# A change to a kernel

A Trainium2 kernel in Tile. Each change is traced through the code before it is run; then its result is given, and at the end why.

## The inputs

From the reference program:

~~~python
D_MODEL = 1024
BATCH = 1
SEQ = 256
DEPTH = 2
N_A = DEPTH // 2
N_B = DEPTH - N_A
N_META = 16
POOL_WINDOWS = (2, 4, 8, 16)
N_POOL_GROUPS = len(POOL_WINDOWS)
POOL_GROUP_DIM = D_MODEL // N_POOL_GROUPS
MAX_WINDOW = max(POOL_WINDOWS)
N_HEADS = 8
QK_NOPE_DIM = 128
QK_ROPE_DIM = 64
V_HEAD_DIM = 128
Q_LORA_RANK = 384
KV_LORA_RANK = 256
ROPE_THETA = 10000.0
ATTN_SCALE = (QK_NOPE_DIM + QK_ROPE_DIM) ** -0.5
Q_BLOCK = 128
N_EXPERT_GROUPS = 4
EXPERTS_PER_GROUP = 8
N_EXPERTS = N_EXPERT_GROUPS * EXPERTS_PER_GROUP
TOP_K_IN_GROUP = 2
D_EXPERT = 256
MOE_GROUP_ROWS = 256
RMS_EPS = 1e-6
NEG_INF = -1e30
D_FF = 2816
NORM_EPS = 1e-6
NSA_HEADS = 8
NSA_KV_HEADS = 2
NSA_GROUP = NSA_HEADS // NSA_KV_HEADS
NSA_HEAD_DIM = 64
CMP_BLOCK = 32
CMP_STRIDE = 16
SEL_BLOCK = 64
SEL_TOPK = 16
WINDOW = 512
FORCE_SCORE = 1e4
SSD_HEADS = 16
SSD_HEAD_DIM = 64
SSD_D_INNER = SSD_HEADS * SSD_HEAD_DIM
SSD_GROUPS = 2
SSD_STATE = 128
SSD_CONV = 4
SSD_CHUNK = 128
SSD_NORM_EPS = 1e-5
def setup_inputs(seed=0):
    out = dict(first_inputs(seed))
    for name, value in second_inputs(seed + 1).items():
        if name != "x":
            out[name + "_2"] = value
    return out
def setup_inputs(seed=0):
    import zlib
    import numpy as np
    out = dict(_drawn_inputs(seed))
    spreads = {}
    factors = {'b_q_norm': 3.362,
     'router_g_bias': 3.202,
     'a_cmp_pe_k_2': 191.128,
     'a_cmp_pe_v_2': 8.0,
     'c_w1_2': 8.0,
     'c_w2_2': 8.0,
     'c_ln_b_2': 5.739,
     'c_k_k_2': 7.438}
    for name, (base, spread) in spreads.items():
        noise = np.random.default_rng([zlib.crc32(name.encode()), seed]).standard_normal(out[name].shape)
        drawn = base * np.exp(spread * noise) if base else spread * noise
        out[name] = __import__('jax').numpy.asarray(drawn.astype(out[name].dtype))
    for name, factor in factors.items():
        out[name] = (out[name] * factor).astype(out[name].dtype)
    return out
~~~

## The kernel

This version passes the check below. Parts that the changes do not touch are left out, as marked.

~~~python
import math
from contextlib import ExitStack, contextmanager
from itertools import zip_longest
import numpy as np
import concourse.bass as bass
import concourse.tile as tile
from concourse import mybir
F32 = mybir.dt.float32
R32 = mybir.dt.float32r
BF16 = mybir.dt.bfloat16
I32 = mybir.dt.int32
AF = mybir.ActivationFunctionType
OP = mybir.AluOpType
AX = mybir.AxisListType
PSUM = bass.MemoryType.PSUM
P = 128
D = 1024
S = 256
# ... lines 19 to 61 left out
def tables():
    i = np.arange(P)
    inv = 10000.0 ** (-np.arange(0, 64, 2, dtype=np.float32) / np.float32(64))
# ... lines 65 to 82 left out
    same = (i[:, None] // 64) == (i[None, :] // 64)
# ... lines 84 to 189 left out
def setup(tc, st, I):
    c = Ctx()
    c.tc, c.nc, c.I = tc, tc.nc, I
    nc = c.nc
    c.cst = st.enter_context(tc.tile_pool(name="cst", bufs=1))
# ... lines 195 to 197 left out
    c.ones = c.cst.tile([P, P], F32, name="ones")
# ... lines 199 to 204 left out
    c.halves, c.half = [], 0
# ... lines 206 to 208 left out
def ring(c, n):
    with c.tc.tile_pool(name=f"ring{len(c.places)}", bufs=1) as p:
# ... lines 211 to 225 left out
def bank(c):
    c.n += 1
    c.turn += 1
    i = c.rot[c.turn % len(c.rot)]
    return c.ps.tile([P, 512], F32, tag=f"ps{i}", name=f"p{c.n}")
@contextmanager
def kept(c, n):
    rot, out = c.rot, []
    for i in rot[-n:]:
        def f(i=i):
            c.n += 1
            return c.ps.tile([P, 512], F32, tag=f"ps{i}", name=f"p{c.n}")
        out.append(f)
    c.rot = rot[:-n]
    yield out
    c.rot = rot
def weave(source, most):
    live, now, n = [], 0.0, 0
    while True:
# ... lines 245 to 253 left out
        now = max(now, e[0])
# ... lines 255 to 266 left out
def halves(c, n):
    with c.tc.tile_pool(name=f"hl{c.n}", bufs=1, side="right") as p:
# ... lines 269 to 279 left out
    c.last = [c.nc.scalar.activation(h[:, :n], w[:, o:o + n], AF.Copy),
              c.nc.vector.tensor_tensor(l[:, :n], w[:, o:o + n], h[:, :n], op=OP.subtract)]
# ... lines 282 to 289 left out
        self.c, self.name, self.K, self.nb, self.free = c, name, K, K * M, free
# ... lines 291 to 330 left out
    def first(self, outs, src, two=2):
# ... lines 332 to 395 left out
class Squares:
    def __init__(self, c, pool, K, name="sum"):
        self.c, self.pool, self.K, self.name, self.k = c, pool, K, name, 0
    def add(self, x, stay=False):
# ... lines 400 to 413 left out
    def done(self, pool, fill=None):
# ... lines 415 to 425 left out
def warm(c, n, after):
    b = bank(c)
    one = c.ones.bitcast(BF16)
    with c.tc.issue_after(after.ins):
        for _ in range(n):
# ... lines 431 to 433 left out
def parts(c, h, l, x, scale=None):
# ... lines 435 to 439 left out
        nc.scalar.activation(h, x, AF.Copy, scale=scale)
        nc.vector.scalar_tensor_tensor(l, x, scale, h, op0=OP.mult, op1=OP.subtract)
def pool_mixer(c, x, v):
    nc, tc = c.nc, c.tc
    tk = toks(L)
    with ExitStack() as st:
# ... lines 446 to 477 left out
        for m in range(KD):
            q = bank(c)
            for t, o, n in tk:
                r = min(144, L - o)
                b = t * 576 + m // 2 * r
                nc.tensor.matmul(q[:, o:o + r], z[:n, t, m * P:m * P + P], band[:n, b:b + r], start=t == 0, stop=t == 2,
                                 skip_group_check=True)
# ... lines 485 to 510 left out
class Route:
# ... lines 512 to 517 left out
    def chunk(self, k):
# ... lines 519 to 524 left out
        for t, o, n in self.tok:
            xk = x[:, k, o:o + n]
            nc.tensor.matmul(self.lg[:n, t], xk, c.wr[:, k], start=k == 0 and t == 0, stop=k == KD - 1,
                             skip_group_check=True)
# ... lines 529 to 535 left out
def moe(c, x, N, layer, gain, then=None, route=None):
# ... lines 537 to 539 left out
    with ExitStack() as st:
# ... lines 541 to 553 left out
        with ExitStack() as s2:
# ... lines 555 to 581 left out
            eight = lambda t: t.rearrange("p t (g e) -> p t g e", g=4)
# ... lines 583 to 593 left out
            def pair():
                em = q.tile([P, T, NE], F32, name="em")
                e = eight(lg[:, :, 4:])
                for i in range(2):
                    m = mx[:, i]
                    nc.vector.tensor_reduce(m, e, axis=AX.X, op=OP.max)
                    yield
                    nc.vector.tensor_tensor(eight(E[:, i]), e, m[:, :, :, None].to_broadcast([P, T, 4, 8]),
                                            op=OP.is_equal)
                    yield
                    w = E[:, i].rearrange("p t (g e) -> p (t g) e", g=4)
                    yield from first_of(c, q, w, w, 8, f"e{i}")
                    if i == 0:
                        nc.vector.scalar_tensor_tensor(eight(em), eight(E[:, 0]), -3.3e38, e, op0=OP.mult, op1=OP.add)
                        e = eight(em)
                        yield
# ... lines 610 to 615 left out
            pr = bank(c)
# ... lines 617 to 654 left out
        def experts(lp, weights=None):
            G = 256
            for gg in range(NG // 2):
# ... lines 658 to 669 left out
                for k in range(KD):
                    xT.append(lp.tile([P, G], F32, name="xT", bufs=XT))
                    pg = bank(c)
# ... lines 673 to 681 left out
                for g in (2 * gg, 2 * gg + 1):
                    so = g % 2 * P
                    po = bank(c)
# ... lines 685 to 698 left out
                    pt = bank(c)
# ... lines 700 to 705 left out
                    for nh in range(2):
                        py = bank(c)
# ... lines 708 to 722 left out
                    for k in range(KD):
                        pz = bank(c)
                        nc.tensor.matmul(pz[:, :N], y[k // 4][:, k % 4 * P:k % 4 * P + P], sc, start=True, stop=True)
                        nc.vector.tensor_tensor(x[:, k], x[:, k], pz[:, :N], op=OP.add)
        with tc.tile_pool(name="exp", bufs=1) as lp:
# ... lines 728 to 736 left out
        more = nc.values_load(nr[:1, :1], min_val=0, max_val=8)
        with tc.For_i(0, more, 1):
            with tc.tile_pool(name="exs", bufs=1) as lp:
# ... lines 740 to 744 left out
            with tc.tile_pool(name="exq", bufs=1) as lp:
# ... lines 746 to 753 left out
def rope(c, p, out, raw, N, o, rows=P, name="rp"):
    nc = c.nc
    pr = bank(c)
# ... lines 757 to 769 left out
def mla(c, x, v, d, dq):
    nc, tc = c.nc, c.tc
    H = 8
    scale = 192.0 ** -0.5
    with ExitStack() as st:
# ... lines 775 to 786 left out
        with tc.tile_pool(name="proj", bufs=1) as q:
            def two(x, gain, n):
# ... lines 789 to 840 left out
        with tc.tile_pool(name="att", bufs=1) as q:
# ... lines 842 to 872 left out
            def head(hd):
# ... lines 874 to 889 left out
                for b in range(2):
                    n = NM + P + b * P
                    qs = slice(b * P, b * P + P)
                    pt = bank(c)
# ... lines 894 to 901 left out
                po = bank(c)
# ... lines 903 to 985 left out
        self.g = p.tile([P, KD], F32, name="pg")
# ... lines 987 to 1000 left out
        t = p.tile([P, S], F32, name="pt", bufs=4)
# ... lines 1002 to 1037 left out
def ffn(c, x, prev, d, wdn, gpre, gpost, then=None):
    nc, tc = c.nc, c.tc
    with ExitStack() as st:
# ... lines 1041 to 1049 left out
        for m in range(NF):
            pg = bank(c)
# ... lines 1052 to 1056 left out
            elif m == 1:
                pg = pn
# ... lines 1059 to 1074 left out
def run(*gens):
    todo = list(gens)
# ... lines 1077 to 1079 left out
def nsa_ssd(c, x, prev, v, d, then=None):
    nc, tc = c.nc, c.tc
    with ExitStack() as st:
# ... lines 1083 to 1100 left out
        with ExitStack() as s1:
# ... lines 1102 to 1110 left out
            R = []
            kcv = {}
            def tokens(t, n, out):
                pt = bank(c)
# ... lines 1115 to 1147 left out
            def cols(a, b):
                late = None
                n = 0
                for m in range(a, b):
                    if m == 0:
                        two, one = bank(c), bank(c)
# ... lines 1154 to 1169 left out
            def compress(i):
# ... lines 1171 to 1175 left out
                nc.scalar.activation(kp[64:, 0, :S - 1], kc[:64, 1:], AF.Copy)
                nc.scalar.activation(kp[:64, 1], kc[64:], AF.Copy)
                nc.vector.tensor_copy(kp[64:, 1, :S - 1], kc[64:, 1:])
                bt = q.tile([P, 16, 2, 15], F32, name="bt")
                for h in range(2):
                    for u in range(2):
                        a = kp[:, h, 16 * u:16 * u + 240].rearrange("p (c w t) -> p w c t", w=8, t=2)[:, :, :, 0]
                        e = pe[:, i, 8 * u:8 * u + 8, None].to_broadcast([P, 8, 15])
# ... lines 1184 to 1196 left out
                po = bank(c)
                if i == 0:
                    for h in range(2):
                        nc.tensor.matmul(po[64 * h:64 * h + 64, :15], w2[:64, 0], hs[:64, 15 * h:15 * h + 15],
                                         start=True, stop=True)
                    nc.vector.tensor_copy(kcm[:, :15], po[:, :15])
                else:
                    for g in range(4):
                        for h in range(2):
                            nc.tensor.matmul(po[32 * g:32 * g + 15, 64 * h:64 * h + 64], hs[:64, 15 * h:15 * h + 15],
                                             w2[:64, 1], start=True, stop=True)
                    for g in range(4):
                        nc.vector.tensor_copy(vcm[32 * g:32 * g + 15], po[32 * g:32 * g + 15, :P])
                yield 1, 0
            def rest():
                yield from cols(21, 27)
                yield from compress(0)
                yield from compress(1)
                yield from cols(27, 31)
            run(cols(0, 21))
            with tc.tile_pool(name="ssd", bufs=1) as q2:
                run(*ssd(c, q2, xc, zs, gdt, v, mh[:, 4:], ml[:, 4:]), rest())
        with ExitStack() as s1:
            h = Normed(c, x, v["n03"], 1.0)
            s1.enter_context(halves(c, 1))
            q = s1.enter_context(tc.tile_pool(name="nsa", bufs=1))
            part = q.tile([P, KD, S], F32, name="part")
            def outer():
                d = Dense(c, "w_outs", 8, KD)
                for m in range(KD):
# ... lines 1227 to 1231 left out
                    nc.scalar.activation(part[:, m], ps, AF.Copy)
# ... lines 1233 to 1238 left out
def nsa(c, q, qf, kf, vt, gdt, kcm, vcm, oh, ol):
    nc = c.nc
    gt = q.tile([P, 2, 24], F32, name="gt")
    nc.scalar.activation(gt, gdt[:, :, :24], AF.Tanh, scale=0.5)
# ... lines 1243 to 1247 left out
    def compressed(b):
        pk = [bank(c), bank(c)]
        for h in range(8):
            rw = slice(64 * (h // 4), 64 * (h // 4) + 64)
# ... lines 1252 to 1257 left out
        for g in range(2):
            pv = pk[g][:, :64].rearrange("p (h n) -> p h n", h=4)[:, :, :15]
            nc.vector.scalar_tensor_tensor(sv[:, 4 * g:4 * g + 4], pv, 0.125,
                                           ca[:, b:b + 1, :15].to_broadcast([P, 4, 15]), op0=OP.mult, op1=OP.add)
        m = q.tile([P, 8], F32, name="cmx", bufs=2)
        nc.vector.tensor_reduce(m, sv, axis=AX.X, op=OP.max)
        nc.vector.tensor_tensor(sv, sv, m[:, :, None].to_broadcast([P, 8, 15]), op=OP.subtract)
        nc.scalar.activation(sv, sv, AF.Exp)
        nc.vector.tensor_tensor(sv, sv, cm[:, b:b + 1, :15].to_broadcast([P, 8, 15]), op=OP.mult)
        nc.vector.tensor_reduce(m, sv, axis=AX.X, op=OP.add)
# ... lines 1268 to 1270 left out
        nc.vector.tensor_tensor(sv, sv, m[:, :, None].to_broadcast([P, 8, 15]), op=OP.mult)
        yield 1.7, 4
        pt = bank(c)
        for g in range(2):
            nc.tensor.transpose(pt[:, g * P:g * P + P], s[:, 4 * g:4 * g + 4].rearrange("p h n -> p (h n)"), c.ident)
        nc.vector.tensor_copy(pcT[:, :, b * P:b * P + P], pt[:, :S].rearrange("p (g t) -> p g t", g=2))
        yield 0.3, 0
    def heads(i):
        pT, sc = {}, {}
        for kv in range(2):
            h = 4 * kv + i
            rw = slice(64 * kv, 64 * kv + 64)
            for b in range(2):
# ... lines 1284 to 1289 left out
                nc.vector.scalar_tensor_tensor(s, ps[:, :2 * n].rearrange("p (r n) -> p r n", r=2), 0.125,
                                               c.t["mask"][:, None, L - n:].to_broadcast([P, 2, n]), op0=OP.mult,
                                               op1=OP.add)
                m = q.tile([P, 4], F32, name="am", bufs=6)
                nc.vector.tensor_reduce(m[:, :2], s, axis=AX.X, op=OP.max, negate=True)
                for br in range(2):
                    nc.scalar.activation(s[:, br], s[:, br], AF.Exp, bias=m[:, br:br + 1],
# ... lines 1297 to 1304 left out
        for kv in range(2):
            t = pT[kv] = q.tile([P, 2, 2, S], F32, name="pT", bufs=3)
            for b in range(2):
                n = P * (b + 1)
                pt = bank(c)
                for br in range(2):
                    for u in range(b + 1):
                        o = (br * (b + 1) + u) * P
                        nc.tensor.transpose(pt[:, o:o + P], sc[kv, b][:, br, u * P:u * P + P], c.ident)
                nc.scalar.activation(t[:, :, :b + 1, b * P:b * P + P],
                                     pt[:, :2 * n].rearrange("p (r u t) -> p r u t", r=2, u=b + 1), AF.Copy)
                yield 0.2 + 0.2 * b, 0.3
        yield 0, 1
        po = bank(c)
        for kv in range(2):
            o = po[64 * kv:64 * kv + 64, :S]
            t = pT[kv]
            vs = slice(64 * kv, 64 * kv + 64)
# ... lines 1323 to 1325 left out
            rc = slice(32 * i, 32 * i + 15)
            nc.tensor.matmul(o, vcm[rc, vs], pcT[rc, kv], start=False, stop=True)
        parts(c, oh[:, i], ol[:, i], po[:, :S])
        yield 3.4, 0
    def first():
        yield from compressed(0)
        yield from compressed(1)
        yield from heads(0)
        yield from heads(2)
    def second():
        yield from heads(1)
        yield from heads(3)
    return first(), second()
SG, CE = 3, 2
def ssd(c, q, xc, zs, gdt, v, oh, ol):
# ... lines 1341 to 1351 left out
    def steps():
# ... lines 1353 to 1356 left out
        nc.vector.tensor_tensor(u, gdt[:, :, 32:], rowv[:, 0:1].to_broadcast([P, 2, H]), op=OP.add)
# ... lines 1358 to 1360 left out
        nc.scalar.activation(dt, dt, AF.Ln, bias=1.0)
# ... lines 1362 to 1365 left out
        nc.vector.scalar_tensor_tensor(da, dt, -1.0, ea[:, None, :].to_broadcast([P, 2, H]), op0=OP.mult, op1=OP.mult)
# ... lines 1367 to 1372 left out
        nc.tensor.matmul(pc[:, :H], c.t["after"], da[:, 0], start=True, stop=True)
# ... lines 1374 to 1376 left out
        for g in range(2):
            nc.tensor.transpose(pb[:, g * P:g * P + P], xc[:, 8 + g, :P], c.ident)
        nc.scalar.activation(bt, pb[:, :S].rearrange("p (g n) -> p g n", g=2), AF.Copy)
# ... lines 1380 to 1385 left out
        nc.vector.tensor_tensor(cb, pcb.rearrange("p (g k t) -> p g k t", g=2, k=2),
                                c.t["upto"][:, None, None, :].to_broadcast([P, 2, 2, P]), op=OP.mult)
        ready.append(1)
        yield 1.2, 0
    def group(g):
# ... lines 1391 to 1393 left out
        else:
            yield from steps()
        hs = slice(8 * g, 8 * g + 8)
        xd = q.tile([P, 2, 8, 64], F32, name="xd", bufs=2)
        for k in range(2):
            pt = bank(c)
            for j in range(4):
                nc.tensor.transpose(pt[:, j * P:j * P + P], xc[:, 4 * g + j, k * P:k * P + P], c.ident)
            nc.vector.tensor_tensor(xd[:, k], pt.rearrange("p (h e) -> p h e", h=8),
                                    dt[:, k, hs, None].to_broadcast([P, 8, 64]), op=OP.mult)
            yield 0.5, 0.2
        xdd = q.tile([P, 8, 64], F32, name="xdd", bufs=2)
        nc.gpsimd.tensor_tensor(xdd, xd[:, 0], dec[:, hs, None].to_broadcast([P, 8, 64]), op=OP.mult)
        sT = q.tile([P, 8, 64], F32, name="sT", bufs=2)
        for k in range(2):
# ... lines 1409 to 1411 left out
            for i in range(2):
                pr = bank(c)
                for j in range(4):
                    h = 8 * g + 4 * i + j
                    nc.tensor.matmul(pr[:, j * P:j * P + P], da[:, k, h:h + 1].to_broadcast([P, P]), c.t["upto"],
                                     start=True, stop=True)
                a = sg[:, 4 * i:4 * i + 4]
                for j in range(4):
                    h = 8 * g + 4 * i + j
                    nc.vector.tensor_scalar(a[:, j], pr[:, j * P:j * P + P], cs[:, k, h:h + 1], 0.0, op0=OP.subtract,
                                            op1=OP.min)
                nc.scalar.activation(a, a, AF.Exp)
                (nc.gpsimd if i else nc.vector).tensor_tensor(a, a, cb[:, g, k:k + 1].to_broadcast([P, 4, P]),
                                                              op=OP.mult)
                if k:
                    e = ce[:, 4 * i:4 * i + 4]
                    nc.scalar.activation(e, pr.rearrange("p (j t) -> p j t", j=4), AF.Exp)
                    (nc.vector if i else nc.gpsimd).tensor_tensor(
                        e, e, xc[:, 10 + g, None, P:].to_broadcast([P, 4, P]), op=OP.mult)
                yield 0.9, 0.4
            if k == 0:
                pst = bank(c)
                nc.tensor.matmul(pst, bt[:, g], xdd.rearrange("p h e -> p (h e)"), start=True, stop=True)
                nc.scalar.activation(sT, pst.rearrange("p (h e) -> p h e", h=8), AF.Copy)
            yield 0.9 * (1 - k), 2.5
            for i in range(2):
                py = bank(c)
                for j in range(4):
                    w = 4 * i + j
                    o = py[64 * (j % 2):64 * (j % 2) + 64, j // 2 * P:j // 2 * P + P]
# ... lines 1442 to 1444 left out
                for j in range(2):
                    m = 4 * g + 2 * i + j
                    o = xc[:, m, k * P:k * P + P]
                    nc.vector.scalar_tensor_tensor(o, o, v["dskip"][:, m:m + 1], py[:, j * P:j * P + P], op0=OP.mult,
# ... lines 1449 to 1456 left out
        for j in range(4):
            m = 4 * g + j
            nc.vector.scalar_tensor_tensor(zs[:, m], zs[:, m], v["ssdn"][:, m:m + 1], r, op0=OP.mult, op1=OP.mult)
            nc.scalar.activation(oh[:, m], zs[:, m], AF.Copy)
            nc.gpsimd.tensor_tensor(ol[:, m], zs[:, m], oh[:, m], op=OP.subtract)
# ... lines 1462 to 1464 left out
def rwkv(c, x, prev, v, d, then=None):
    nc, tc = c.nc, c.tc
    NP = KD
    with ExitStack() as st:
        p = st.enter_context(tc.tile_pool(name="rw", bufs=1))
        KR = p.tile([P, NP, 4, 2, 64], F32, name="KR")
        bb = [p.tile([P, S], F32, name="bb", bufs=NP) for _ in range(NP)]
        kt = [p.tile([P, S], F32, name="kt", bufs=NP) for _ in range(NP)]
        Vt = p.tile([P, NP, 4, 64], F32, name="Vt")
        lg = p.tile([P, 2 * D], F32, name="lg")
        ld = lg.rearrange("p (t n) -> p t n", t=2)
        gg = lg.rearrange("p (m n) -> p m n", m=NP)
        bon = p.tile([P, NP, 4], F32, name="bon")
        dc = p.tile([P, NP, 4], F32, name="dc")
        inv = p.tile([P, 2, 32, 32], F32, name="inv")
        T = p.tile([P, 32, 32], F32, name="T32")
        def xs():
            return [[p.tile([P, S], R32, name="xs", tag=f"xs{i}", bufs=NP) for i in range(2)] for _ in range(NP)]
        table(c, p, "tabr", TABR)
        ps = bank(c)
        for k in range(KD):
            prev.chunk(k)
            nc.scalar.activation(kt[k], x[:, k], AF.Square)
            for t in range(2):
                nc.tensor.matmul(ps[:, t:t + 1], kt[k][:, t * P:t * P + P], c.ones[:, :1], start=k == 0 and t == 0,
                                 stop=k == KD - 1, skip_group_check=True)
        r = spread(c, p, ps, toks(S), D, c.eps6)[:, :S]
        prev.close()
        with tc.tile_pool(name="rwp", bufs=1) as q:
            at = rwkv_in(c, p, q, x, r, v, d, KR, bb, kt, Vt, ld, gg, dc, inv, T, xs)
        o = {}
# ... lines 1496 to 1502 stand in the diff
            nc.vector.tensor_tensor(part[m], part[m], ps, op=OP.add)
            h.add(m, part[m])
        with halves(c, 2):
            dense(c, "cw_o1", 4, KD, S, lambda k: o[4 + k], ev, then=then)
    return h
def rwkv_in(c, p, q, x, r, v, d, KR, bb, kt, Vt, ld, gg, dc, inv, T, xs):
    nc = c.nc
    NP = KD
    four = lambda t: t.rearrange("p (c n) -> p c n", c=4)
    half = [slice(0, 64), slice(64, 128)]
    temp = lambda name: q.tile([P, S], F32, name=name, tag="tmp", bufs=6)
    sc = q.tile([P, 24], F32, name="sc")
    nc.vector.tensor_scalar(sc[:, :8], v["a0"], 0.5, None, op0=OP.mult)
    nc.vector.tensor_scalar(sc[:, 16:], v["ka"], 0.5, None, op0=OP.mult)
# ... lines 1517 to 1519 left out
    nc.scalar.dma_start(w0, bass.AP(tensor=w0d.tensor, offset=w0d.offset, ap=[[0, P], [1, D]]))
# ... lines 1521 to 1527 left out
    def mix(i, k, out=None, eng=nc.gpsimd):
        t = mixed(temp("xi"), i, k)
        a, b = out or [q.tile([P, S], R32, name=n, bufs=KD) for n in ("xsh", "xsl")]
        nc.scalar.activation(a, t, AF.Copy)
        eng.tensor_tensor(b, t, a, op=OP.subtract)
        return a, b
    def net(low, w, k, *srcs):
        for i in range(2):
            nc.tensor.matmul(low[:, i * S:i * S + S], w[:, (2 * k + i) * P:(2 * k + i + 1) * P], srcs[i],
                             start=k == 0 and i == 0, stop=k == KD - 1, skip_group_check=True)
# ... lines 1538 to 1540 left out
    for k in range(KD):
        nc.vector.scalar_tensor_tensor(h[:, k, 1:], x[:, k], v["n12"][:, k:k + 1], r, op0=OP.mult, op1=OP.mult)
        nc.gpsimd.tensor_tensor(xx[:, k], h[:, k, :S], h[:, k, 1:], op=OP.subtract)
        mix(2, k, xk[k], nc.vector if k % 2 else nc.gpsimd)
    sq = {}
    rn = q.tile([P, 2, NP, 2], F32, name="rn")
    with kept(c, 3) as keep:
        stat, low, lowg = [f() for f in keep]
        def ev(m, ps):
            nc.scalar.activation(kt[m], ps, AF.Copy)
            nc.scalar.activation(KR[:, m, :, 0], four(ps), AF.Copy, scale=v["kk"][:, m:m + 1])
            sq[m] = temp("ksq")
            nc.scalar.activation(sq[m], ps, AF.Square, scale=v["kk"][:, m:m + 1])
# ... lines 1554 to 1564 left out
        for m in range(NP):
# ... lines 1566 to 1579 left out
            if m == 5:
# ... lines 1581 to 1583 left out
                nc.scalar.activation(ha, low[:, S:], AF.Copy)
            if m == 6:
                hg = p.tile([P, 2, S], F32, name="hg")
                nc.scalar.activation(hg, lowg.rearrange("p (i n) -> p i n", i=2), AF.Tanh, scale=0.5)
                nc.vector.tensor_scalar(hg, hg, 0.5, 0.5, op0=OP.mult, op1=OP.add)
        headsums(NP - 1)
        nc.scalar.activation(rn, stat[:, :32].rearrange("p (t m g) -> p t m g", t=2, m=NP), AF.Sqrt)
    nc.vector.tensor_scalar(rn, rn, 1e-12, None, op0=OP.max)
    nc.vector.reciprocal(rn, rn)
    for t in range(2):
        ts = slice(t * P, t * P + P)
        for n in range(2):
            ns = slice(n * 512, n * 512 + 512)
            pw = bank(c)
            nc.tensor.matmul(pw, hw[:, ts], w2[:, ns], start=True, stop=True)
            u = q.tile([P, 512], F32, name="u", bufs=2)
            nc.vector.tensor_tensor(u, pw, w0[:, ns], op=OP.add)
            nc.scalar.activation(u, u, AF.Tanh, scale=0.5)
            e = -0.5 * math.exp(-0.5)
            nc.vector.tensor_scalar(ld[:, t, ns], u, e, e, op0=OP.mult, op1=OP.add)
    def rate(m):
        ps = bank(c)[:, :S]
        nc.tensor.matmul(ps, w2[:, D + m * P:D + m * P + P], ha, start=True, stop=True)
        t, r = temp("th"), temp("ka")
        nc.scalar.activation(t, ps, AF.Tanh, scale=0.5, bias=sc[:, m:m + 1])
        nc.vector.tensor_scalar(bb[m], t, 0.5, 0.5, op0=OP.mult, op1=OP.add)
        nc.scalar.activation(r, t, AF.Identity, scale=sc[:, 16 + m:17 + m], bias=sc[:, 8 + m:9 + m])
        nc.vector.tensor_tensor(kt[m], kt[m], r, op=OP.mult)
    def scaled(m):
        pk = bank(c)
        for t in range(2):
            for g, s in enumerate(half):
                nc.tensor.matmul(pk[s, t * P:t * P + P], rn[:, t, m, g:g + 1].to_broadcast([P, 64]), c.ident,
# ... lines 1617 to 1623 left out
        nc.scalar.activation(tv(di), cs[:, 1], AF.Exp, scale=-1.0)
        nc.scalar.activation(tv(dx), cs[:, 0], AF.Exp)
        nc.scalar.activation(KR[:, m, :, 1].rearrange("p (t u) n -> p t u n", t=2),
                             cs[:, 1].rearrange("p t (u n) -> p t u n", u=2), AF.Exp)
        kn = temp("kn")
        nc.vector.tensor_tensor(four(kn), KR[:, m, :, 0], four(pk[:, :S]), op=OP.mult)
        nc.vector.tensor_tensor(KR[:, m, :, 0], four(kn), four(dx), op=OP.mult)
        nc.gpsimd.tensor_tensor(bb[m], bb[m], kn, op=OP.mult)
        nc.vector.tensor_tensor(bb[m], bb[m], di, op=OP.mult)
        nc.gpsimd.tensor_tensor(kt[m], kt[m], di, op=OP.mult)
        nc.vector.tensor_copy(dc[:, m], KR[:, m, :, 1, 63])
    def values(d, i, t):
        ps = bank(c)[:, :S]
        ts = slice(t * P, t * P + P)
        for k in range(KD):
            a, b = d.part(2 * i + k // 4)
            ks = slice(k % 4 * S, k % 4 * S + S)
            mm3(c, ps, xv[k][0][:, ts], xv[k][1][:, ts], a[:, ks], b[:, ks], k == 0, k == KD - 1)
        for u, s in enumerate(half):
            for g in range(2):
                nc.scalar.activation(Vt[half[1 - g], 2 * i:2 * i + 2, 2 * t + u],
                                     ps[s].rearrange("p (m g i) -> p g m i", m=2, g=2)[:, g], AF.Copy)
    at = inv[:, 0]
    def gram(m):
        pg = bank(c)[:, :S]
        for j in range(4):
            for s in half:
                nc.tensor.matmul(pg[s, 64 * j:64 * j + 64], bb[m][s, 64 * j:64 * j + 64], KR[s, m, j, 0], start=True,
                                 stop=True)
        a = pg.rearrange("p (x u t) -> p u x t", x=4, u=2)
        tmp = q.tile([P, 4, 32], F32, name="gt", bufs=2)
        nc.scalar.activation(tmp, a[:, 0], AF.Copy, scale=c.t["uind"][:, 0:1])
        nc.vector.scalar_tensor_tensor(at[:, :, 4 * m:4 * m + 4].rearrange("p t x -> p x t"), a[:, 1],
                                       c.t["uind"][:, 1:2], tmp, op0=OP.mult, op1=OP.add)
    with kept(c, 4) as keep:
        pr = [f() for f in keep]
        outs = [pr[m // 2][:, m % 2 * S:m % 2 * S + S] for m in range(NP)]
        for m in range(NP):
            rate(m)
        for m in range(NP):
# ... lines 1664 to 1666 left out
        gram(NP - 1)
        invert(c, p, inv, T)
        xv = xs()
        for k in range(KD):
            if k % 2 == 0:
                w = wload(c, "cw_r", k // 2)
            hi, lo = split(c, w, k % 2 * D)
            for m in range(NP):
                ms = slice(m * P, m * P + P)
                mm3(c, outs[m], hi[:, ms], lo[:, ms], *xr[k], k == 0 and m % 2 == 0, k == KD - 1)
            mix(3, k, xv[k], nc.vector)
        for m in range(NP):
            nc.vector.tensor_tensor(KR[:, m, :, 1], four(outs[m]), KR[:, m, :, 1], op=OP.mult)
    d = Dense(c, "cw_v", KD, NP)
# ... lines 1681 to 1684 left out
    for m in range(NP):
# ... lines 1686 to 1688 left out
        nc.scalar.activation(gg[:, m], ps, AF.Copy)
    return at
def invert(c, q, inv, T):
    nc = c.nc
    n = 32
    A = inv[:, 1]
    flat = lambda t: t.rearrange("p a b -> p (a b)")
    nc.gpsimd.memset(T, 0.0)
    nc.gpsimd.memset(flat(T)[:, 0:n * n:n + 1], 1.0)
    nc.vector.transpose(flat(A), flat(inv[:, 0]))
    for s in range(n - 1):
        k = n - 1 - s
        tmp = q.tile([P, 16 * 16], F32, name="t32", bufs=1)
        tv = tmp[:, :k * (s + 1)].rearrange("p (t s) -> p t s", t=k)
        sh = [P, k, s + 1]
        getattr(nc, INVE).tensor_tensor(tv, A[:, s + 1:, s:s + 1].to_broadcast(sh), T[:, s:s + 1, :s + 1].to_broadcast(sh),
# ... lines 1705 to 1716 stand in the diff
    for g, s, o in heads:
        nc.scalar.dma_start(lng[o], bass.AP(tensor=d.tensor, offset=d.offset + 64 * g, ap=[[0, 64], [128, NP], [1, 64]]))
    epsg = q.tile([P, 1], F32, name="epsg", bufs=1)
    nc.vector.memset(epsg, 64e-5)
    gq = c.t["gq"].rearrange("p (e t) -> p e t", e=4)
    have = {"inv": 0, "front": 0, "room": 0}
    part = []
    def bonus(n):
        ps = bank(c)
        for m in range(4 * n, 4 * n + 4):
            t = q.tile([P, S], F32, name="prk", bufs=1)
            nc.vector.scalar_tensor_tensor(four(t), KR[:, m, :, 1], v["rk"][:, m:m + 1], four(kt[m]), op0=OP.mult,
                                           op1=OP.mult)
            for i in range(2):
                o = 8 * i + 2 * (m % 4)
                nc.tensor.matmul(ps[:, o:o + 2], t[:, i * P:i * P + P], c.t["hind"], start=True, stop=True)
        for u, s in enumerate(half):
            for g in range(2):
                nc.vector.tensor_copy(
                    bon[half[1 - g], 4 * n:4 * n + 4].rearrange("p m (t u) -> p u t m", u=2)[:, u],
                    ps[s, :16].rearrange("p (t m g) -> p g t m", t=2, m=4)[:, g])
    def outer(m, wait):
        ps = room()
        for k in range(4):
            mm3(c, ps, *e.block(m, k), *outs[k], k == 0, k == 3)
            if k % 2:
                yield 0.65, wait
        part.append(p.tile([P, S], F32, name="part", tag="xs0", bufs=NP))
        nc.scalar.activation(part[m], ps, AF.Copy)
    e = Dense(c, "cw_o0", 4, KD)
    def fill():
        bonus(0)
        yield 0.9, 0
        bonus(1)
        yield 0.9, 0
        while not all(k in outs for k in range(4)):
            yield 0, 1
# ... lines 1754 to 1885 stand in the diff
    def inverted():
        while have["front"] < INV:
            yield 0, 0.1
        with c.tc.issue_after(last[0].ins):
            nc.vector.transpose(inv[:, 0].rearrange("p a b -> p (a b)"), T.rearrange("p a b -> p (a b)"))
            nc.vector.transpose(inv[:, 1], T.rearrange("p t s -> p s t"))
        have["inv"] = 1
    more = [fill(), inverted()]
    def source():
        if more:
# ... lines 1896 to 1908 stand in the diff
        weave(source, 8)
    return part
def body(tc, I, out):
    with ExitStack() as st:
        c = setup(tc, st, I)
        x = block1(c)
        v = second(c, st)
        gu = {(l, i): Dense(c, f"gu{l}{i}", KD, 2 * NF) for l in range(2) for i in (1, 2)}
        win = Dense(c, "w_in", KD, 31)
        gu[0, 1].ahead(AHEAD)
        n = lambda l, i: v[f"n{l}{i}"]
        x = x[:, :, NM:]
        h = Final(c, x, v["final"])
        h = ffn(c, x, h, gu[0, 1], "dn01", n(0, 0), n(0, 1), win)
        h = nsa_ssd(c, x, h, v, win, gu[0, 2])
# ... lines 1924 to 1933 left out
def kernel(**inputs):
    import concourse.bacc as bacc
    from concourse.bass_utils import run_bass_kernel_spmd
# ... lines 1937 to 1949 left out
    return np.ascontiguousarray(y.transpose(2, 1, 0).reshape(1, S, D))
~~~

## The check

Each version is built for the chip and then run in the instruction-level simulator with its race detector on. The run must end, and the outputs must be finite and agree with the reference within bounds. A version can fail by a data race, a semaphore race, a deadlock, NaN or inf, wrong values, a read of memory that it has not written, or a refusal by the build. The simulator fills memory that was never written with NaN and refuses most reads of bytes that still belong to an earlier tile. Tile gives a tile its slot at its first write; tiles of one tag take their slots in the order in which the code first writes them, while other ready work may be reordered; a deadlock over slots is found when the kernel is built.

## Change 1, to the kernel above

~~~diff
--- before.py
+++ after.py
@@ -1496,7 +1496,7 @@
         def result(m):
             o[m] = [p.tile([P, S], R32, name=f"o{n}", tag=n, bufs=NP) for n in ("bb", "kt")]
             return o[m]
-        with tc.tile_pool(name="rec", bufs=3) as q:
+        with tc.tile_pool(name="rec", bufs=LIVE) as q:
             part = rwkv_rec(c, p, q, v, at, KR, bb, kt, Vt, gg, bon, dc, inv, T, o, result)
         h = Normed(c, x, v["n13"], 1.0)
         def ev(m, ps):
@@ -1705,12 +1705,18 @@
                                 op=OP.mult)
         getattr(nc, INVE).tensor_tensor(T[:, s + 1:, :s + 1], T[:, s + 1:, :s + 1], tv, op=OP.subtract)
     return T
-PACE, INV = 1.0, 2
+PACE, INV, LIVE, BKB = 1.0, 1, 2, 1
+DUM = (1, 1, 1, 2)
+def idle(c, b, n):
+    one = c.ones.bitcast(BF16)
+    for _ in range(n):
+        c.nc.tensor.matmul(b[:, 2 * P:], one[:, :P], one, start=True, stop=True, skip_group_check=True)
 def rwkv_rec(c, p, q, v, at, KR, bb, kt, Vt, gg, bon, dc, inv, T, outs, result):
     nc = c.nc
     NP, NC = KD, 4
     four = lambda t: t.rearrange("p (c n) -> p c n", c=NC)
     half = [slice(0, 64), slice(64, 128)]
+    one = lambda name: four(p.tile([P, S], F32, name=name, tag="xs1", bufs=NP))
     heads = [(h, half[h], half[1 - h]) for h in range(2)]
     lng = q.tile([P, NP, 64], F32, name="lng", bufs=1)
     d = c.I["lngrow"]
@@ -1754,132 +1760,165 @@
         for m in range(KD):
             yield from outer(m, PACE)
     sub = lambda e: gq[:, None, 2 * e:2 * e + 2].to_broadcast([P, NC, 2, 64])
-    def pair(m):
-        bk = q.tile([P, NC, 2, 64], F32, name="bk")
-        W1 = q.tile([P, NC, 2, 2, 64], F32, name="W1")
-        X = q.tile([P, NC, 2, 64], F32, name="X")
+    NJ = NC - 1
+    def quad(n):
+        ms = (2 * n, 2 * n + 1)
+        two = slice(2 * n, 2 * n + 2)
+        bk = q.tile([P, 2, NC, 2, 64], F32, name="bk", bufs=BKB)
+        W1 = q.tile([P, 2, NC, 2, 2, 64], F32, name="W1")
+        X = q.tile([P, 2, NC, 2, 64], F32, name="X")
+        G = q.tile([P, 2, NC, 2, 64], F32, name="G")
+        BK = q.tile([P, 2, 2, NJ, 64], F32, name="BK")
+        dg = q.tile([P, 2 * NJ, 64], F32, name="dg")
         for h, s, o in heads:
-            nc.scalar.activation(bk[s, :, h], four(bb[m][s]), AF.Copy)
-            nc.vector.tensor_copy(bk[s, :, 1 - h], four(kt[m][s]))
-            nc.vector.tensor_copy(X[o, :, h], Vt[o, m])
-            nc.scalar.activation(W1[s, :, h], KR[s, m], AF.Copy)
-            nc.vector.memset(X[s, 0, h], 0.0)
-        yield 0, 1.5
-        G = q.tile([P, NC, 2, 64], F32, name="G")
-        for h, s, o in heads:
-            pg = bank(c)
-            for j in range(NC):
-                nc.tensor.matmul(pg[:, j * P:j * P + P], bk[s, j].rearrange("p i n -> p (i n)"),
-                                 KR[s, m, j].rearrange("p e n -> p (e n)"), start=True, stop=True)
-            pg = pg.rearrange("p (j e t) -> p j e t", j=NC, e=2)
-            nc.vector.tensor_tensor(G[s], pg[s], sub(0)[s], op=OP.mult)
-            last[:] = [nc.vector.tensor_tensor(W1[o, :, h], pg[o], sub(1)[o], op=OP.mult)]
-            yield 0.9, 0
-        BK = q.tile([P, 2, NC, 64], F32, name="BK")
+            nc.gpsimd.tensor_tensor(dg[s].rearrange("p (i j) n -> p i j n", i=2),
+                                    c.ident[s, None, None, s].to_broadcast([64, 2, NJ, 64]),
+                                    dc[s, two, :NJ, None].to_broadcast([64, 2, NJ, 64]), op=OP.mult)
+        dg = dg.rearrange("p (i j) n -> p i j n", i=2)
+        for i, m in enumerate(ms):
+            for h, s, o in heads:
+                nc.scalar.activation(bk[s, i, :, h], four(bb[m][s]), AF.Copy)
+                nc.vector.tensor_copy(bk[s, i, :, 1 - h], four(kt[m][s]))
+        yield 0, 1.0
+        for i, m in enumerate(ms):
+            for h, s, o in heads:
+                pg = bank(c)
+                for j in range(NC):
+                    nc.tensor.matmul(pg[:, j * P:j * P + P], bk[s, i, j].rearrange("p i n -> p (i n)"),
+                                     KR[s, m, j].rearrange("p e n -> p (e n)"), start=True, stop=True)
+                pg = pg.rearrange("p (j e t) -> p j e t", j=NC, e=2)
+                nc.vector.tensor_tensor(G[s, i], pg[s], sub(0)[s], op=OP.mult)
+                last[:] = [nc.vector.tensor_tensor(W1[o, i, :, h], pg[o], sub(1)[o], op=OP.mult)]
+                yield 0.9, 0
         for h, s, o in heads:
             pt = bank(c)
-            for j in range(NC):
-                nc.tensor.transpose(pt[:, j * 64:j * 64 + 64], bk[s, j].rearrange("p i n -> p (i n)"), c.ident[s, s])
-            nc.scalar.activation(BK[:, h], four(pt[:, :S]), AF.Copy)
+            for i, m in enumerate(ms):
+                for j in range(NJ):
+                    a = (i * NJ + j) * 64
+                    nc.tensor.matmul(pt[:, a:a + 64], bk[s, i, j].rearrange("p i n -> p (i n)"), dg[s, i, j],
+                                     start=True, stop=True)
+            nc.scalar.activation(BK[:, h].rearrange("p i j n -> p (i j n)"), pt[:, :2 * NJ * 64], AF.Copy)
+        for h, s, o in heads:
+            nc.scalar.activation(W1[s, :, :, h].rearrange("p i j e n -> p (i j) (e n)"),
+                                 KR[s, two].rearrange("p i j e n -> p (i j) (e n)"), AF.Copy)
+            nc.gpsimd.tensor_copy(X[o, :, :, h], Vt[o, two])
         now["front"] = 0
         have["front"] += 1
         while not have["inv"]:
             yield 0, 0.5
         D2 = []
-        for i in (1, 0):
-            t = q.tile([P, NC, 2, 32], F32, name=f"D{i}", bufs=2)
-            nc.gpsimd.tensor_tensor(t, inv[:, i, :, 4 * m:4 * m + 4].rearrange("p t c -> p c t")[:, :, None].to_broadcast([P, NC, 2, 32]),
-                                    c.t["uind"][:, None, :, None].to_broadcast([P, NC, 2, 32]), op=OP.mult)
+        for e in (1, 0):
+            t = q.tile([P, 8, 2, 32], F32, name=f"D{e}", bufs=1)
+            nc.gpsimd.tensor_tensor(t, inv[:, e, :, 8 * n:8 * n + 8].rearrange("p t c -> p c t")[:, :, None].to_broadcast([P, 8, 2, 32]),
+                                    c.t["uind"][:, None, :, None].to_broadcast([P, 8, 2, 32]), op=OP.mult)
             D2.append(t.rearrange("p c u t -> p c (u t)"))
         Dr, Dt = D2
-        yield 0.5, 0.5
+        yield 0.9, 0.5
         pw = bank(c)
-        W = q.tile([P, NC, 64], F32, name="W")
+        W = [one("W") for _ in ms]
+        eight = lambda t: t.rearrange("p (c n) -> p c n", c=8)
         with c.tc.issue_after(at.ins):
-            for j in range(NC):
+            for a in range(8):
                 for h, s, o in heads:
-                    nc.tensor.matmul(pw[s, 64 * j:64 * j + 64], G[s, j, 0], Dr[s, j], start=True, stop=True)
-        nc.scalar.activation(W, four(pw[:, :S]), AF.Copy)
-        yield 0.7, 0.8
+                    nc.tensor.matmul(pw[s, 64 * a:64 * a + 64], G[s, a // NC, a % NC, 0], Dr[s, a], start=True, stop=True)
+        for i in range(2):
+            nc.scalar.activation(W[i], four(pw[:, i * S:i * S + S]), AF.Copy)
+        yield 0.9, 0.8
         pz = bank(c)
-        Tt = q.tile([P, NC, 64], F32, name="Tt")
+        Tt = q.tile([P, 8, 64], F32, name="Tt")
+        for a in range(8):
+            for h, s, o in heads:
+                nc.tensor.matmul(pz[s, 64 * a:64 * a + 64], W[a // NC][s, a % NC], Dt[s, a], start=True, stop=True)
+        nc.vector.tensor_tensor(Tt, Dt, eight(pz), op=OP.subtract)
+        yield 0.9, 0.8
+        py = banks[n % LIVE]()
         for j in range(NC):
+            pr, pz = bank(c), None
+            if j < NJ:
+                pz = bank(c)
             for h, s, o in heads:
-                nc.tensor.matmul(pz[s, 64 * j:64 * j + 64], W[s, j], Dt[s, j], start=True, stop=True)
-        nc.vector.tensor_tensor(Tt, Dt, four(pz[:, :S]), op=OP.subtract)
-        yield 0.7, 0.8
-        py = banks[m % 3]()
-        SD = None
-        for j in range(NC):
-            pr = bank(c)
+                r = slice(0, P) if j else o
+                for i in range(2):
+                    nc.tensor.matmul(pr[s, 64 * i:64 * i + 64], W1[r, i, j, h, 0], X[r, i, j, h], start=True, stop=True)
             for h, s, o in heads:
-                nc.tensor.matmul(pr[s, :64], W1[:, j, h, 0], X[:, j, h], start=True, stop=True)
-                nc.tensor.matmul(py[o, 64 * j:64 * j + 64], W1[:, j, h, 1], X[:, j, h], start=j == 0, stop=False,
-                                 skip_group_check=True)
-            R = q.tile([P, 64], F32, name="R")
-            nc.scalar.activation(R, pr[:, :64], AF.Copy, scale=-1.0)
-            yield 0.35, 0.8
+                r = slice(0, P) if j else o
+                for i in range(2):
+                    a = (i * NC + j) * 64
+                    nc.tensor.matmul(py[o, a:a + 64], W1[r, i, j, h, 1], X[r, i, j, h], start=i == j == 0, stop=False,
+                                     skip_group_check=True)
+                    if 0 < j < NJ:
+                        nc.tensor.matmul(pz[s, 64 * i:64 * i + 64], dg[s, i, j], X[s, i, j, h], start=i == 0, stop=False,
+                                         skip_group_check=True)
+            R = q.tile([P, 2, 64], F32, name="R")
+            idle(c, pr, DUM[0])
+            two2 = lambda t: t.rearrange("p (i n) -> p i n", i=2)
+            nc.scalar.activation(R, two2(pr[:, :P]), AF.Copy, scale=-1.0)
+            yield 0.7, 0.5
             pu = bank(c)
+            for i in range(2):
+                for h, s, o in heads:
+                    nc.tensor.matmul(pu[s, 64 * i:64 * i + 64], Tt[s, i * NC + j], R[s, i], start=True, stop=True)
+            idle(c, pu, DUM[1])
+            nc.vector.tensor_copy(X[half[0], :, j, 0], two2(pu[half[0], :P]))
+            nc.scalar.activation(X[half[1], :, j, 1], two2(pu[half[1], :P]), AF.Copy)
+            yield 0.25, 0.5
+            if pz is not None:
+                for h, s, o in heads:
+                    for i in range(2):
+                        nc.tensor.matmul(pz[s, 64 * i:64 * i + 64], BK[:, h, i, j], X[:, i, j, h], start=j == i == 0,
+                                         stop=True, skip_group_check=True)
+                idle(c, pz, DUM[2])
+                nc.vector.tensor_copy(X[half[0], :, j + 1, 0], two2(pz[half[0], :P]))
+                nc.scalar.activation(X[half[1], :, j + 1, 1], two2(pz[half[1], :P]), AF.Copy)
             for h, s, o in heads:
-                nc.tensor.matmul(pu[s, :64], Tt[s, j], R[s], start=True, stop=True)
-            nc.vector.tensor_copy(X[half[0], j, 0], pu[half[0], :64])
-            nc.scalar.activation(X[half[1], j, 1], pu[half[1], :64], AF.Copy)
-            yield 0.2, 0.8
-            if j < NC - 1:
-                pz = bank(c)
-                for h, s, o in heads:
-                    nc.tensor.matmul(pz[s, :64], BK[:, h, j], X[:, j, h], start=True, stop=True)
-                new = q.tile([P, 64], F32, name="SD")
-                for h, s, o in heads:
-                    ST = X[s, j + 1, h]
-                    if j:
-                        nc.vector.scalar_tensor_tensor(ST, pz[s, :64], dc[s, m, j:j + 1], SD[s], op0=OP.mult, op1=OP.add)
-                    else:
-                        nc.vector.tensor_scalar(ST, pz[s, :64], dc[s, m, j:j + 1], None, op0=OP.mult)
-                    if j < NC - 2:
-                        nc.gpsimd.tensor_scalar(new[s], ST, dc[s, m, j + 1:j + 2], None, op0=OP.mult)
-                SD = new
-            for h, s, o in heads:
-                nc.tensor.matmul(py[o, 64 * j:64 * j + 64], G[s, j, 1], X[s, j, h], start=False, stop=True,
-                                 skip_group_check=True)
-            yield 0.35, 0.8
+                for i in range(2):
+                    a = (i * NC + j) * 64
+                    nc.tensor.matmul(py[o, a:a + 64], G[s, i, j, 1], X[s, i, j, h], start=False, stop=True,
+                                     skip_group_check=True)
+            yield 0.5, 0.5
         return py
-    def norm(m, py):
-        bv = q.tile([P, NC, 64], F32, name="bv", bufs=2)
-        nc.gpsimd.tensor_tensor(bv, Vt[:, m], bon[:, m, :, None].to_broadcast([P, NC, 64]), op=OP.mult)
-        yv = four(py[:, :S])
-        stt = q.tile([P, NC, 6], F32, name="bst")
-        mv = q.tile([P, NC, 2], F32, name="bmv")
-        rs = q.tile([P, NC], F32, name="brs")
-        nb = q.tile([P, NC], F32, name="bnb")
-        for j in range(NC):
+    def norm(n, py):
+        ms = (2 * n, 2 * n + 1)
+        two = slice(2 * n, 2 * n + 2)
+        bv = [one("bv") for _ in ms]
+        for i, m in enumerate(ms):
+            nc.gpsimd.tensor_tensor(bv[i], Vt[:, m], bon[:, m, :, None].to_broadcast([P, NC, 64]), op=OP.mult)
+        yv = py.rearrange("p (c n) -> p c n", c=8)
+        stt = q.tile([P, 8, 6], F32, name="bst")
+        mv = q.tile([P, 8, 2], F32, name="bmv")
+        rs = q.tile([P, 8], F32, name="brs")
+        nb = q.tile([P, 8], F32, name="bnb")
+        for j in range(8):
             nc.vector.bn_stats(stt[:, j], yv[:, j])
-        for j in range(NC):
+        for j in range(8):
             nc.vector.bn_aggr(mv[:, j], stt[:, j])
         nc.scalar.activation(rs, mv[:, :, 1], AF.Sqrt, bias=epsg)
         yield 0, 2.0
         nc.vector.reciprocal(rs, rs)
         nc.vector.scalar_tensor_tensor(nb, mv[:, :, 0], -1.0, rs, op0=OP.mult, op1=OP.mult)
-        z = q.tile([P, NC, 64], F32, name="z", bufs=2)
-        for j in range(NC):
-            nc.scalar.activation(z[:, j], yv[:, j], AF.Identity, scale=rs[:, j:j + 1], bias=nb[:, j:j + 1])
-        nc.gpsimd.tensor_tensor(z, z, lng[:, m:m + 1].to_broadcast([P, NC, 64]), op=OP.mult)
-        nc.vector.tensor_tensor(z, z, bv, op=OP.add)
+        z = [one("z") for _ in ms]
+        for j in range(8):
+            nc.scalar.activation(z[j // NC][:, j % NC], yv[:, j], AF.Identity, scale=rs[:, j:j + 1], bias=nb[:, j:j + 1])
+        for i, m in enumerate(ms):
+            nc.gpsimd.tensor_tensor(z[i], z[i], lng[:, m:m + 1].to_broadcast([P, NC, 64]), op=OP.mult)
+            nc.vector.tensor_tensor(z[i], z[i], bv[i], op=OP.add)
         yield 0, 3.0
         po = bank(c)
-        for j in range(NC):
-            for h, s, o in heads:
-                nc.tensor.matmul(po[s, 64 * j:64 * j + 64], z[o, j], c.ident[o, o], start=True, stop=True)
-        t = q.tile([P, S], F32, name="yg", bufs=2)
-        nc.vector.scalar_tensor_tensor(t, po[:, :S], v["lnb"][:, m:m + 1], gg[:, m], op0=OP.add, op1=OP.mult)
-        a, b = result(m)
-        nc.scalar.activation(a, t, AF.Copy)
-        nc.gpsimd.tensor_tensor(b, t, a, op=OP.subtract)
-        yield 0.4, 0
-    done, todo = [], list(range(NP))
+        for i, m in enumerate(ms):
+            for j in range(NC):
+                for h, s, o in heads:
+                    a = (i * NC + j) * 64
+                    nc.tensor.matmul(po[s, a:a + 64], z[i][o, j], c.ident[o, o], start=True, stop=True)
+            t = q.tile([P, S], F32, name="yg", bufs=2)
+            nc.vector.scalar_tensor_tensor(t, po[:, i * S:i * S + S], v["lnb"][:, m:m + 1], gg[:, m], op0=OP.add, op1=OP.mult)
+            a, b = result(m)
+            nc.scalar.activation(a, t, AF.Copy)
+            nc.gpsimd.tensor_tensor(b, t, a, op=OP.subtract)
+            yield 0.4, 0
+    done, todo = [], list(range(NP // 2))
     now = {"front": 0, "pairs": 0}
     def whole(m):
-        py = yield from pair(m)
+        py = yield from quad(m)
         now["pairs"] -= 1
         done.append(norm(m, py))
     last = []
@@ -1896,13 +1935,13 @@
             return more.pop(0)
         if done:
             return done.pop(0)
-        if todo and not now["front"] and now["pairs"] < 3:
+        if todo and not now["front"] and now["pairs"] < LIVE:
             now["front"] = 1
             now["pairs"] += 1
             return whole(todo.pop(0))
     c.rot = c.rot[:3] + c.rot[4:] + c.rot[3:4]
-    with kept(c, 4) as banks:
-        rooms = banks[3]()
+    with kept(c, LIVE + 1) as banks:
+        rooms = banks[LIVE]()
         def room():
             have["room"] = 1 - have["room"]
             return rooms[:, have["room"] * S:have["room"] * S + S]
~~~

### Trace

1. Hunks in order.
- Pool "rec": bufs 3 becomes LIVE = 2.
- Constants INV = 1, LIVE = 2, BKB = 1; new `idle` writes dummy matmuls into `b[:, 2*P:]`.
- `one`: new tiles in pool p, tag "xs1", bufs 8.
- `pair` becomes `quad` (two m per call): bk (bufs 1), W1, X, G, BK, new dg; transposes become matmuls against dg; the memset of X and the SD chain go; pz accumulates the decayed state; pr and py matmuls use `r`.
- `norm` handles 8 chunks; bv and z use "xs1".
- todo is range(4); `kept(c, 3)`: banks[0], banks[1] for py, banks[2] for rooms.

2. `idle` operands. `c.ones` is [128,128] fp32, so its bf16 view is [128,256]. Output `b[:, 256:]` has 256 columns, lhsT is [128,128], rhs is [128,256]. Shapes agree and the output stays in one bank. Real results in pr, pu, pz use columns 0:128, disjoint from 256:512. Its `start=True` clears written-bits only; the Trainium skill's "PSUM — Partial Sum Buffer" states that data stays. Does accumulation follow an idle? On pr and pu no matmul follows; on pz, `idle(c, pz, DUM[2])` comes after the last BK matmul. No sum is lost.

3. Removed memset: is `X[s, i, 0, h]` read unwritten? At j = 0, `r = o`, so pr and py read `X[o, i, 0, h]`, written by `tensor_copy(X[o, :, :, h], Vt[o, two])`. The dg matmul needs `0 < j`. After pu, the copies write `X[half[0], :, 0, 0]` and `X[half[1], :, 0, 1]`, which is `X[s, :, 0, h]` for both heads, before `X[:, i, 0, h]` is read. For j = 1 to 3, the pz copies of trip j-1 write the s rows. All reads are covered, and dropping zero rows leaves the product the same.

4. State arithmetic. Before: state(j+1) = dc_j·(BK_j^T X_j) + dc_j·state(j). Now BK = bk^T·diag(dc_j), whose columns are key channels and become the output partitions of pz, so the product is scaled per channel by dc_j. The matmul `dg[s,i,j]^T X[s,i,j,h]` reads state(j) before the pu copies overwrite it, giving dc_j·state(j). The sums match. Flags for j = 1, head h: dg i = 0 starts and clears quadrants of s; i = 1 overwrites columns 64:128; both BK matmuls add. For j = 0, `start=j == i == 0` starts once per head. py: `start=i == j == 0` once per head on quadrants o, and all eight column blocks fit 512. Correct.

5. Bank rotation. With 8 banks and 3 kept, 5 rotate. pz is taken in the first segment of trip j and last written two yields later. Between can stand: pu of the same quad, up to pr, pz, pu of the other quad or the banks of its front, and po of a norm. Can five calls pass, so that a new tile with pz's tag is written before pz's BK matmuls? pz, then pu, pr', pz', then one more reaches four; at j > 0 a fifth would wait for pz's release while its write stands ahead of pz's BK matmuls in the code, a slot deadlock if those matmuls wait for it. `weave` is left out, so the count cannot be closed; a fifth call needs a front, a norm or a second step of the other quad within about 1.95 time units.

6. PSUM row tiles. The Trainium skill's "PSUM — Partial Sum Buffer" warns that two TensorE writes from different row tiles of one tiling mode into one bank × quadrant collide, and that different row tiles need software synchronisation. Queue order alone does not give that, since tiles overlap in the array. Each new write is checked by (rows, output partitions).
- pw, pz in the front, pu: rows s to partitions s; heads use different quadrants.
- pt: one bank per head, rows s only.
- po: rows o to partitions s, different quadrants per head.
- pr at j = 0: rows o to partitions s, then idle on all 128 rows, which shares array rows with both.
- pz at j > 0: rows s to partitions s, later full rows.

7. py at j = 0. Head 0: `matmul(py[o, a:a+64], W1[r,...], X[r,...])` with r = o = 64:128 runs on row tile 64, output partitions 64:128. Later in the same trip, `matmul(py[o, a:a+64], G[s, i, 0, 1], X[s, i, 0, h])` runs on rows s = 0:64, output partitions 64:128 of the same bank. Two different row tiles write one bank and the same quadrants. Before the change the first write used all 128 rows, so the pairing is new. Is there a wait between them? The pr matmuls precede the py matmuls in the code, then `idle(c, pr, 1)` follows the py matmuls. R reads `pr[:, :P]` on ScalarE; same-bank accesses of two engines within a tile are serialised, so R waits for idle on pr. The Trainium skill's "TensorE: Matmul & The Clock Gate" states that matmuls complete in program order, so that wait covers the py writes provided they are issued ahead of idle. The chain then runs R, pu matmuls, X copies, and the G matmul waits on `X[s, i, 0, h]`. The chain closes the hazard if the scheduler keeps py ahead of idle; no dependency forces this, since py and pr are different tiles, though py's operands are ready when pr's are. Even otherwise, full-row BK and idle matmuls stand between, though they are no wait.

8. Engines and operands. GpSimd touches dg, ident, dc, X, Vt, all SBUF. `dg[s]` has both inputs on partitions s. The X copy pattern [64, 2, 4, 64] has three free dims. `W1[s, :, :, h]` merges (i j) with strides 1024 and 256, and (e n) with 64 and 1: both merge. `KR[s, two]` merges likewise. `BK[:, h]` is 384 contiguous elements. `inv[..., 8n:8n+8]` matches gram's index 4m + x, so a = 4i + j.

9. Slots. bk with one buffer: its readers, pg and pt matmuls, are all in the front, and `now["front"]` admits one front at a time. D0, D1 with one buffer: quad 0 reads Dt until Tt, two yields after writing it. Quad 1's D write waits for quad 0's pz matmuls and Tt, which need only W of quad 0, so no cycle through GpSimd arises unless bank tags cross; few banks intervene. py: quad 2 reuses banks[0], whose readers in `norm(0)` are started first because `done` is popped before `todo`. Tag "xs1": 8 slots, the xv tiles are dead after the value projection; W lives briefly, bv and z four per norm, at most 4 + 8 only if everything overlaps, and earlier tiles release without depending on later ones. bv's last reader sits one 2.0 yield on. `result` needs bb and kt slots, released after the fronts and `bonus`.

10. Space per partition in "rec". Before: bk 6, W1 12, X 6, G 6, BK 6, D 4, W 3, Tt 3, R and SD 1.5, bv 2, z 2 = 51.5 KiB. After: bk 4, W1 16, X 8, G 8, BK 6, dg 3, D 4, Tt 4, R 1 = 54 KiB. Growth is about 2.5 KiB; the total cannot be formed.

11. Weighing. No fault is certain. Values and written bytes close. Possible faults, in order: a slot deadlock from the long-lived pz among five rotating banks, or from single-buffered D; the row-tile pair on py at j = 0; SBUF space. The riskiest new access is the py pair, closed by `idle(c, pr, DUM[0])` followed by the R read and the X copies. The forecast is a pass, with moderate confidence.

Verdict before the run: it passes the check (chance of passing: 60 in 100).

### Result

The version passed the check.

## Why change 1 passed

A near version failed with a data race:

~~~text
PsumBankConflict: PSUM bank conflict (core 0): PE WRITE(p990_18205) and the earlier PE WRITE(p990_18205) both use PSUM bank 7, partitions 0-31, and nothing orders them: the earlier instruction is PE instruction #9393 and engine PE is only synchronized with PE instructions through #9382. PSUM collision: two Tensor Engine matmuls from different row tiles (stationary operands at SBUF partitions 0 and 64, tiling mode 64x128) write the same PSUM bank quadrant (partitions 0-127 and 0-127) without ordering. The PE array runs different row tiles of one tiling mode concurrently; on trn2 this is NRT error 1004 (PSUM_COLLISION) at 4 or more fp32 columns per matmul and silently wrong sums at 1-2 columns [cut]
~~~

From that version to this one:

~~~diff
--- before.py
+++ after.py
@@ -1791,12 +1791,12 @@
                 last[:] = [nc.vector.tensor_tensor(W1[o, i, :, h], pg[o], sub(1)[o], op=OP.mult)]
                 yield 0.9, 0
-        for i, m in enumerate(ms):
+        for h, s, o in heads:
             pt = bank(c)
-            for h, s, o in heads:
+            for i, m in enumerate(ms):
                 for j in range(NJ):
-                    a = (h * NJ + j) * 64
+                    a = (i * NJ + j) * 64
                     nc.tensor.matmul(pt[:, a:a + 64], bk[s, i, j].rearrange("p i n -> p (i n)"), dg[s, i, j],
                                      start=True, stop=True)
-            nc.scalar.activation(BK[:, i].rearrange("p h j n -> p (h j n)"), pt[:, :2 * NJ * 64], AF.Copy)
+            nc.scalar.activation(BK[:, h].rearrange("p i j n -> p (i j n)"), pt[:, :2 * NJ * 64], AF.Copy)
         for h, s, o in heads:
             nc.scalar.activation(W1[s, :, :, h].rearrange("p i j e n -> p (i j) (e n)"),
@@ -1866,5 +1866,5 @@
                 for h, s, o in heads:
                     for i in range(2):
-                        nc.tensor.matmul(pz[s, 64 * i:64 * i + 64], BK[:, i, h, j], X[:, i, j, h], start=j == i == 0,
+                        nc.tensor.matmul(pz[s, 64 * i:64 * i + 64], BK[:, h, i, j], X[:, i, j, h], start=j == i == 0,
                                          stop=True, skip_group_check=True)
                 idle(c, pz, DUM[2])
~~~

The most fragile place is the new block that builds BK. Each `matmul(pt[:, a:a + 64], bk[s, i, j]..., dg[s, i, j])` contracts over the 64 partitions `s` of one head. Its stationary operand has 2 × 64 = 128 columns, so the output covers all 128 partitions of `pt`. Head 0 uses the row tile at partition 0, head 1 the one at partition 64.

The deciding rule is the one cited in step 6: two TensorE writes from different row tiles of one tiling mode into one bank × quadrant collide, and software must order them. The message states the same rule.

The passing version takes `pt = bank(c)` inside `for h, s, o in heads`. A bank then receives six matmuls (2 × 3, columns 0:384), all on rows `s`.

The near version took `pt` per `i` with the heads inside: head 0 wrote columns 0:192 and head 1 columns 192:384 of one bank, with no wait between them. The message names stationary operands at partitions 0 and 64, tiling mode 64x128 and outputs on partitions 0-127, which fits these matmuls; the two versions differ only in the loop over `pt` and the layout of `BK`, and the conflict is gone once each head has its own `pt`. Disjoint columns do not protect. The earlier transposes also had one `pt` per head. The simulator's pass settles nothing about a chip (not run).

The trace in hindsight. Step 6 decided it: it applied the row-tile rule to each new write and closed pt with "one bank per head, rows s only", the line the near version lacked.

The last sentence of step 7 is unsupported: if the first py matmuls were issued after `idle(c, pr, DUM[0])`, no printed dependency would place the BK or idle matmuls between them and the G matmuls.

The result settles, for this build and schedule, the slot deadlock of steps 5 and 9, the space doubt of step 10, and step 7's py pair, which raised no conflict. Step 11 ranked py as the riskiest access; the near failure lay at pt. Step 5 assumed 8 banks and rested on `weave`; step 9 rested on `weave` and on the loop that calls the value projection, all left out.

To carry over. When a change merges or reorders loops of matmuls that contract over 64 partitions, list row tile, bank and output quadrants for each matmul. Different row tiles of one tiling mode writing one bank × quadrant need separate PSUM tiles, or a wait or an explicit drain between them, even at disjoint columns.
